# A change to a kernel

A Trainium2 kernel in Tile for eight cores. Each change is traced through the code before it is run; then its result is given, and at the end why.

## The inputs

From the reference program:

~~~python
D_MODEL = 1024
BATCH = 1
SEQ = 256
DEPTH = 4
CHUNK = 64
Q_BLOCK = 128
N_MIXERS = 3
N_FOX = (DEPTH + 2) // 3
N_GLA = (DEPTH + 1) // 3
N_HGRN = DEPTH // 3
EPS = 1e-6
FOX_HEADS = 16
FOX_HEAD_DIM = D_MODEL // FOX_HEADS
FOX_IN = 4 * D_MODEL + FOX_HEADS
GLA_HEADS = 4
GLA_DK = D_MODEL // 2 // GLA_HEADS
GLA_DV = D_MODEL // GLA_HEADS
GLA_RANK = 16
GLA_TAU = 16.0
GLA_IN = 2 * GLA_HEADS * GLA_DK + 2 * D_MODEL + GLA_RANK
HGRN_EXPAND = 128
HGRN_HEADS = D_MODEL // HGRN_EXPAND
HGRN_DV = D_MODEL // HGRN_HEADS
HGRN_IN = 4 * D_MODEL
PEER_HEADS = 8
PEER_NKEYS = 128
PEER_EXPERTS = PEER_NKEYS * PEER_NKEYS
PEER_DQ = 256
PEER_TOPK = 16
PEER_TOKEN_BLOCK = 128
kernel_name = "hybrid_fox_gla_hgrn2_peer_trunk"
_drawn_inputs = setup_float32
def setup_float32(seed: int = 0) -> dict:
    key = jax.random.key(0)
    ks = jax.random.split(key, 24)
    nrm = jax.random.normal
    D = D_MODEL
    f32 = jnp.float32
    return {
        "x": nrm(ks[0], (BATCH, SEQ, D), f32),
        "norm_mix": 1.0 + 0.05 * nrm(ks[1], (DEPTH, D), f32),
        "norm_ffn": 1.0 + 0.05 * nrm(ks[2], (DEPTH, D), f32),
        "fox_w_in": nrm(ks[3], (N_FOX, D, FOX_IN), f32) * D ** -0.5,
        "fox_b_f": 2.0 + 0.5 * nrm(ks[4], (N_FOX, FOX_HEADS), f32),
        "fox_q_gain": 1.0 + 0.05 * nrm(ks[5], (N_FOX, FOX_HEAD_DIM), f32),
        "fox_k_gain": 1.0 + 0.05 * nrm(ks[6], (N_FOX, FOX_HEAD_DIM), f32),
        "fox_w_out": nrm(ks[7], (N_FOX, D, D), f32) * D ** -0.5,
        "gla_w_in": nrm(ks[8], (N_GLA, D, GLA_IN), f32) * D ** -0.5,
        "gla_w_up": nrm(ks[9], (N_GLA, GLA_RANK, GLA_HEADS * GLA_DK), f32) * GLA_RANK ** -0.5,
        "gla_b_alpha": 0.1 * nrm(ks[10], (N_GLA, GLA_HEADS * GLA_DK), f32),
        "gla_out_gain": 1.0 + 0.05 * nrm(ks[11], (N_GLA, GLA_HEADS, GLA_DV), f32),
        "gla_w_out": nrm(ks[12], (N_GLA, D, D), f32) * D ** -0.5,
        "hgrn_w_in": nrm(ks[13], (N_HGRN, D, HGRN_IN), f32) * D ** -0.5,
        "hgrn_lb_logits": 0.5 * nrm(ks[14], (DEPTH, D), f32),
        "hgrn_out_gain": 1.0 + 0.05 * nrm(ks[15], (N_HGRN, HGRN_HEADS, HGRN_DV), f32),
        "hgrn_w_out": nrm(ks[16], (N_HGRN, D, D), f32) * D ** -0.5,
        "peer_w_q": nrm(ks[17], (DEPTH, D, PEER_HEADS * PEER_DQ), f32) * D ** -0.5,
        "peer_sub_keys": nrm(ks[18], (DEPTH, PEER_HEADS, 2, PEER_NKEYS, PEER_DQ // 2), f32) * (PEER_DQ // 2) ** -0.5,
        "peer_u": nrm(ks[19], (DEPTH, PEER_EXPERTS, D), f32) * D ** -0.5,
        "peer_v": nrm(ks[20], (DEPTH, PEER_EXPERTS, D), f32) * (PEER_HEADS * PEER_TOPK) ** -0.5,
    }
def setup_float32(seed=0):
    import zlib
    import numpy as np
    out = dict(_drawn_inputs(seed))
    spreads = {}
    factors = {'fox_k_gain': 2.739}
    for name, (base, spread) in spreads.items():
        noise = np.random.default_rng([zlib.crc32(name.encode()), seed]).standard_normal(out[name].shape)
        drawn = base * np.exp(spread * noise) if base else spread * noise
        out[name] = __import__('jax').numpy.asarray(drawn.astype(out[name].dtype))
    for name, factor in factors.items():
        out[name] = (out[name] * factor).astype(out[name].dtype)
    return out
def setup_inputs():
    return {k: jnp.asarray(v).astype(jnp.bfloat16) for k, v in setup_float32(0).items()}
~~~

## The kernel

This version passes the check below. Parts that the changes do not touch are left out, as marked.

~~~python
from concourse import mybir
import concourse.bass as bass
F32 = mybir.dt.float32
BF = mybir.dt.bfloat16
U32 = mybir.dt.uint32
AF = mybir.ActivationFunctionType
OP = mybir.AluOpType
AX = mybir.AxisListType
ALL = ("core_a", "core_b", "hbm")
EPS = 1e-6
T = 256
GROUPS = [list(range(8))]
# ... lines 13 to 26 left out
def kernel(tc, ins, outs):
    P = bass.MemoryType.PSUM
    with tc.tile_pool(name="cst", bufs=1) as cst, \
         tc.tile_pool(name="act", bufs=1) as act, \
         tc.tile_pool(name="wk", bufs=1) as wk, \
         tc.tile_pool(name="wts", bufs=1) as wts, \
         tc.tile_pool(name="big", bufs=16) as big, \
         tc.tile_pool(name="pa", bufs=4, space=P) as pa, \
         tc.tile_pool(name="pg", bufs=2, space=P) as pg, \
         tc.tile_pool(name="ph", bufs=2, space=P) as ph:
        Trunk(tc, ins, outs, cst, act, wk, wts, big, pa, pg, ph).run()
class Trunk:
    def __init__(self, tc, ins, outs, cst, act, wk, wts, big, pa, pg, ph):
        self.tc, self.nc, self.ins, self.outs = tc, tc.nc, ins, outs
        self.cst, self.act, self.wk, self.wts, self.big = cst, act, wk, wts, big
        self.pa, self.pg, self.ph = pa, pg, ph
        self.act_fence = None
    def acc(self, name):
        return self.pa.tile([128, 512], F32, name=name, tag="a")
    def ps(self, name):
        return self.pg.tile([128, 512], F32, name=name, tag="g")
    def psh(self, name):
        return self.ph.tile([128, 512], F32, name=name, tag="h")
    def after(self, inst, earlier):
        self.tc.add_manual_dep(inst.ins, earlier.ins.name,
                               mybir.DependencyInfo(mybir.DependencyClass.NoSync, mybir.DependencyReason.DATA),
                               reason="act table order")
    def mm(self, *args, **kw):
        self.mark = self.nc.tensor.matmul(*args, **kw)
        return self.mark
    def warm(self, n):
        pt = self.psh("warm")
        for _ in range(n):
            self.mm(pt[:].rearrange("p (a b) -> p a b", a=4), self.ones[:],
                    self.ones[:].rearrange("p (o n) -> p o n", o=1).to_broadcast([128, 4, 128]), start=True, stop=True)
    def hold(self, dma, inst):
        if inst is not None:
            self.tc.add_manual_dep(dma.ins, inst.ins.name,
# ... lines 65 to 67 left out
    def fenced(self, inst):
        if self.act_fence is not None:
            self.after(inst, self.act_fence)
        return inst
    def ln_exp_tables(self, behind=None):
# ... lines 73 to 81 left out
    def allgather(self, out, in_):
        self.xchg(out, in_, repeat="R p f -> S p R f")
    def alltoall(self, out, in_):
        self.xchg(out, in_, rearrange="R p S f -> S p R f")
    def consts(self):
        nc, cst, ins = self.nc, self.cst, self.ins
        t = lambda shape, dt, name: cst.tile(shape, dt, name=name)
        self.idb = t([128, 128], BF, "idb")
# ... lines 90 to 110 left out
        self.epsc = t([128, 1], F32, "epsc")
        nc.vector.memset(self.epsc[:], EPS)
        self.init_h()
        pt = self.ps("nmT")
        ptb = pt[:].bitcast(BF)
# ... lines 116 to 122 left out
        self.idf = t([128, 128], F32, "idf")
        self.after(nc.vector.tensor_copy(self.idf[:], self.idb[:]), self.hl_inst)
        pt2 = self.ps("smT")
        ptb = pt2[:].bitcast(BF)
        nc.tensor.transpose(ptb[:, 0:16], smr[:], self.idb[0:16, 0:16])
        self.sm = t([128, 16], F32, "smf")
        nc.vector.tensor_copy(self.sm[:], ptb[:, 0:16])
        self.bf = t([128, 4], F32, "bff")
        self.after(nc.vector.tensor_copy(self.bf[:], bfr[:]), self.hl_inst)
        nc.vector.tensor_scalar(self.sm[:, 0:2], self.sm[:, 0:2], 0.125, None, OP.mult)
        self.ones64 = t([128, 128], BF, "ones64")
# ... lines 134 to 136 left out
        self.ntri = t([128, 256], BF, "ntri")
        nc.gpsimd.memset(self.ntri[:], -1.0)
        nc.gpsimd.affine_select(out=self.ntri[:], in_=self.ntri[:], compare_op=OP.is_ge, fill=0.0,
                                base=0, pattern=[[1, 256]], channel_multiplier=-1)
        self.nmask = t([128, 128], BF, "nmask")
        nc.gpsimd.memset(self.nmask[:], 0.0)
        nc.gpsimd.affine_select(out=self.nmask[:], in_=self.nmask[:], compare_op=OP.is_ge, fill=-1e30,
# ... lines 144 to 151 left out
        for hi in range(2):
            nc.gpsimd.affine_select(out=e64[32 * hi:32 * hi + 32], in_=e64[32 * hi:32 * hi + 32], compare_op=OP.is_ge, fill=0.0,
                                    base=0, pattern=[[1, 128]], channel_multiplier=-4)
            nc.gpsimd.affine_select(out=e64[32 * hi:32 * hi + 32], in_=e64[32 * hi:32 * hi + 32], compare_op=OP.is_ge, fill=0.0,
# ... lines 156 to 159 left out
        mk = nc.vector.tensor_reduce(out=self.mask4[:], in_=self.idf[:].rearrange("p (b r) -> p r b", r=4), axis=AX.X, op=OP.add)
        self.after(mk, self.hl_inst)
    def load_x(self):
        nc = self.nc
        xs = self.wts.tile([128, 8, 1024], BF, name="xs", tag="w_out", bufs=1)[0:32, 0, :]
        nc.sync.dma_start(out=xs, in_=self.ins["x"][0])
        self.hL = self.act.tile([128, 8, 32], F32, name="hL")
        self.xs = xs
    def rows(self, w):
        return w.rearrange("(k j) n -> j k n", j=128)
    def cols(self, out, w, start, n):
        self.hold(self.nc.sync.dma_start(out=out, in_=self.rows(w)[:, :, bass.ds(start, n)]), self.w_gate)
    def load_mixer(self, l):
        nc, ins, pid = self.nc, self.ins, self.pid
        m, j = l % 3, l // 3
        w = self.wts.tile([128, 8, 640], BF, name="w_in", tag="w_in", bufs=1)
        wf = self.wts.tile([128, 8, 16], BF, name="w_f", tag="w_f", bufs=1)
# ... lines 177 to 183 stand in the diff
            hd = pid // 2
            self.cols(wf[:, :, 0:16], src, 3072, 16)
            self.cols(w[:, :, 0:128], src, hd * 128, 128)
            self.cols(w[:, :, 128:256], src, 512 + hd * 128, 128)
            self.cols(w[:, :, 256:384], src, 1024 + pid * 128, 128)
            self.cols(w[:, :, 384:512], src, 1024 + (hd * 4 + 1 - pid) * 128, 128)
            self.cols(w[:, :, 512:640], src, 2048 + pid * 128, 128)
        else:
            src = ins["hgrn_w_in"][0]
            for i in (1, 0, 2, 3):
                self.cols(w[:, :, i * 128:(i + 1) * 128], src, 1024 * i + pid * 128, 128)
        return w, wf
    def load_route(self, l):
        nc, ins = self.nc, self.ins
        wq = self.wts.tile([128, 8, 256], BF, name="w_q", tag="w_q", bufs=1)
        self.hold(nc.sync.dma_start(out=wq[:], in_=self.rows(ins["peer_w_q"][l])), self.w_gate)
        sk = self.wts.tile([128, 2, 128], BF, name="sk", tag="sk", bufs=1)
        nc.sync.dma_start(out=sk[:], in_=ins["peer_sub_keys"][l, 0].rearrange("s k d -> k s d"))
        self.sk = sk
        return wq
    def rsqrt_mean(self, ssq, n, name):
# ... lines 205 to 207 left out
        self.fenced(nc.scalar.activation(r[:, 0:w], ssq, AF.Ln, bias=self.epsc[:, 0:1], scale=1.0 / n))
        nc.scalar.activation(r[:, 0:w], r[:, 0:w], AF.Exp, scale=-0.5)
        return r
    def projT(self, out, w, hn):
        o = out.rearrange("p (r l) -> p r l", r=8)
        for k in range(8):
            i = self.mm(o, w[:, k, :], hn[:, :, k, :], start=(k == 0), stop=(k == 7))
            if k == 0:
                self.first = i if self.first is None else self.first
    def proj(self, out, w, hn, g):
        for k in range(8):
            self.mm(out, hn[:, k, g * 128:(g + 1) * 128], w[:, k, :], start=(k == 0), stop=(k == 7))
    def sigmoid(self, x, name):
        s = self.log_sigmoid(x, [128, T], name)
        self.nc.scalar.activation(s[:], s[:], AF.Exp)
        return s
    def log_sigmoid(self, x, shape, name):
        nc = self.nc
        e = self.wk.tile(shape, F32, name=name + "e", tag="lse")
        nc.scalar.activation(e[:], x, AF.Abs)
        self.fenced(nc.scalar.activation(e[:], e[:], AF.Exp, scale=-1.0))
        nc.scalar.activation(e[:], e[:], AF.Ln, bias=1.0)
# ... lines 230 to 309 stand in the diff
    def linattn(self, q, k, C, vt, nv, scale, logk=None):
        nc = self.nc
        c4 = C[:].rearrange("p (c t) -> p c t", c=4)
        mid = c4[:, :, 31:32]
        dq = self.wk.tile([128, 4, 64], F32, name="dq", tag="dq")
        nc.vector.tensor_tensor(dq[:], c4, mid.to_broadcast([128, 4, 64]), OP.subtract)
        self.fenced(nc.scalar.activation(dq[:], dq[:], AF.Exp))
        qt = self.wk.tile([128, T], BF, name="qt", tag="qt")
        nc.vector.scalar_tensor_tensor(qt[:], q, scale, dq[:].rearrange("p c t -> p (c t)"), OP.mult, OP.mult)
        if logk is not None:
            W, lb = logk
            mb = self.wk.tile([128, 4, 1], F32, name="mb", tag="mb")
            nc.vector.tensor_scalar(mb[:], mid, lb, None, OP.add)
        kts = []
        for i in range(4):
            n = 64 * (i + 1)
            kt = self.wk.tile([128, T], BF, name="kt", tag="kt", bufs=4)
            if logk is not None:
                nc.scalar.activation(kt[:, 0:n], W[:, 0:n], AF.Exp, bias=mb[:, i, :], scale=-1.0)
            else:
                ek = self.wk.tile([128, T], F32, name="ek", tag="ek", bufs=2)
                nc.scalar.activation(ek[:, 0:n], C[:, 0:n], AF.Exp, bias=C[:, 64 * i + 31:64 * i + 32], scale=-1.0)
                nc.vector.tensor_tensor(kt[:, 0:n], k[:, 0:n], ek[:, 0:n], OP.mult)
            kts.append(kt)
        outs = [self.acc(f"lo{b}") for b in range(nv)]
        for i in range(4):
            ts = slice(64 * i, 64 * i + 64)
            n = 64 * (i + 1)
            pp = self.ps("pp")
            pt = self.wk.tile([128, 2, 64], BF, name="pt", tag="pt", bufs=2)
            blocks = [(0, min(n, 128))] + ([(1, n - 128)] if n > 128 else [])
            for sb, rows in blocks:
                self.mm(pp[0:rows, sb * 64:sb * 64 + 64], kts[i][:, sb * 128:sb * 128 + rows], qt[:, ts],
                                 start=True, stop=True)
                diag = sb == i // 2
                if not diag:
                    nc.scalar.copy(pt[0:rows, sb, :], pp[0:rows, sb * 64:sb * 64 + 64])
                else:
                    msk = self.m00[:] if rows == 64 else self.m01[:]
                    nc.vector.tensor_tensor(pt[0:rows, sb, :], pp[0:rows, sb * 64:sb * 64 + 64], msk, OP.mult)
            for b in range(nv):
# ... lines 351 to 356 stand in the diff
        ss = self.ps("sso")
        for x, o in enumerate(os_):
            sq = self.wk.tile([128, T], BF, name="sqo", tag="sqo")
            nc.scalar.activation(sq[:], o, AF.Square)
            self.mm(ss[:, 0:T], self.ones[:], sq[:], start=(x == 0), stop=(x == len(os_) - 1))
        r = self.rsqrt_mean(ss[:, 0:T], n, "ro")
        gs = self.wk.tile([128, T], F32, name="gs", tag="gs")
        nc.vector.tensor_tensor(gs[:], gate, sg[:], OP.mult)
        nc.vector.scalar_tensor_tensor(gs[:], gs[:], gain, r[:], OP.mult, OP.mult)
        o = self.wk.tile([128, T], BF, name="o", tag="o")
        nc.vector.tensor_tensor(o[:], os_[0], gs[:], OP.mult)
        return o
    def gla(self, hn, w, wf):
# ... lines 370 to 376 stand in the diff
        self.projT(pqk[:, 0:T], w[:, :, 0:128], hn)
        pla = self.ps("pla")
        self.mm(pla[:, 0:T], self.wup[:], low[:], start=True, stop=True)
        xa = self.wk.tile([128, T], F32, name="xa", tag="xa")
        nc.vector.tensor_scalar(xa[:], pla[:, 0:T], self.sm[:, 6:7], None, OP.add)
        la = self.log_sigmoid(xa[:], [128, T], "la")
        nc.vector.tensor_scalar(la[:], la[:], 1.0 / 16.0, None, OP.mult)
        C = self.wk.tile([128, T], F32, name="C", tag="C")
        nc.vector.tensor_tensor_scan(C[:], self.onesr[:], la[:], 0.0, OP.mult, OP.add)
        self.projT(pqk[:, T:2 * T], w[:, :, 128:256], hn)
        hc = self.contiguous(hn)
        pv = self.ps("pv2")
        vt = self.wk.tile([128, 2, 256], BF, name="vt2", tag="vt2")
        for g in range(2):
            self.proj(pv[:, g * 256:(g + 1) * 256], w[:, :, 256:512], hc, g)
        nc.scalar.copy(vt[:].rearrange("p g f -> p (g f)"), pv[:])
        os_ = self.linattn(pqk[:, 0:T], pqk[:, T:2 * T], C, vt, 2, 128 ** -0.5)
        pr = self.psh("pr")
        self.projT(pr[:, 0:T], w[:, :, 512:640], hn)
        sg = self.sigmoid(pr[:, 0:T], "sg")
        return self.outnorm(os_, 256, self.sm[:, 4:5], pr[:, 0:T], sg)
    def hgrn(self, hn, w):
# ... lines 399 to 405 stand in the diff
        ls = self.log_sigmoid(f[:], [128, T], "ls")
        gt = self.wk.tile([128, T], F32, name="gt", tag="gs")
        nc.scalar.activation(gt[:], ls[:], AF.Exp)
        nc.scalar.activation(gt[:], gt[:], AF.Ln, bias=self.lb[:, 0:1], scale=self.lb[:, 1:2])
        C = self.wk.tile([128, T], F32, name="C", tag="C")
        nc.vector.tensor_tensor_scan(C[:], self.onesr[:], gt[:], 0.0, OP.mult, OP.add)
        W = self.wk.tile([128, T], F32, name="W", tag="xa")
        nc.vector.tensor_tensor(W[:], f[:], ls[:], OP.subtract)
        nc.vector.tensor_tensor(W[:], W[:], C[:], OP.add)
        hc = self.contiguous(hn)
        pv = self.ps("pv")
        vt = self.wk.tile([128, 2, 128], BF, name="vt", tag="vt")
        for g in range(2):
            self.proj(pv[:, g * 128:(g + 1) * 128], w[:, :, 256:384], hc, g)
        nc.scalar.copy(vt[:].rearrange("p g f -> p (g f)"), pv[:, 0:256])
        os_ = self.linattn(pqf[:, 0:T], None, C, vt, 1, 128 ** -0.5, (W, self.lb[:, 2:3]))
        pr = self.psh("pr")
        self.projT(pr[:, 0:T], w[:, :, 384:512], hn)
        sg = self.sigmoid(pr[:, 0:T], "sg2")
        return self.outnorm(os_, 128, self.sm[:, 5:6], pr[:, 0:T], sg)
    def outproj(self, o, wout, row):
        nc = self.nc
        og = self.act.tile([128, 8, 32], BF, name="og", tag="og")
        self.alltoall(og[:], o[:].rearrange("p (s l) -> p s l", s=8))
        self.fill(3, self.layer)
        self.norm_begin(row)
        for h in range(2):
            py = self.ps("pyo")
            for k in range(4 * h, 4 * h + 4):
                for r in range(8):
                    i = self.mm(py[:, (k % 4) * 32:(k % 4 + 1) * 32], wout[:, r, k * 128:(k + 1) * 128], og[:, r, :],
                                     start=(k % 4 == 0 and r == 0), stop=(k % 4 == 3 and r == 7))
                    if k == r == 0:
                        self.reach(("out", self.layer), i)
            nc.vector.tensor_tensor(self.hL[:, 4 * h:4 * h + 4], self.hL[:, 4 * h:4 * h + 4],
                                    py[:, 0:128].rearrange("p (k l) -> p k l", k=4), OP.add)
            self.norm_piece(4 * h, 4 * h + 4)
        return self.norm_end()
    def route(self, sp, g, behind=None):
        nc, wk = self.nc, self.wk
        sp4 = sp[:, g * 256:(g + 1) * 256].rearrange("p (t k) -> p t k", t=2)
        mx = wk.tile([128, 2], F32, name="rmx", tag="rmx", bufs=2)
# ... lines 448 to 499 left out
    def gates(self, slr, g):
        nc, wk, act = self.nc, self.wk, self.act
# ... lines 502 to 511 left out
        O = wk.tile([128, 8, 128], BF, name="O", tag="O", bufs=2)
# ... lines 513 to 515 left out
        self.rep_first[g] = None
        for vp in range(2):
# ... lines 518 to 522 left out
            for x in range(4):
                v, ty, xs = 2 * vp + x // 2, x % 2, slice(x * 128, x * 128 + 128)
                last = self.fenced(nc.scalar.activation(e1[:, xs], rep[:, xs], AF.Exp, bias=scr[:, v, 1 - ty, 1:2]))
            for vv in range(2):
                v = 2 * vp + vv
                D = wk.tile([128, 2, 128], BF, name="D", tag="D", bufs=4)
                for ty in range(2):
                    xs = slice((2 * vv + ty) * 128, (2 * vv + ty + 1) * 128)
                    nc.vector.scalar_tensor_tensor(D[:, ty], rep[:, xs], scr[:, v, 1 - ty, 0:1], e1[:, xs], OP.is_ge, OP.mult)
                for w in range(4):
                    P = slice(32 * w, 32 * w + 32)
                    vs = slice(v * 128, (v + 1) * 128)
                    self.mm(gp[w][:, vs], D[P, 0, :], O[P, 2 * v + 1, :], start=True, stop=False, tile_position=(32 * w, 0))
                    self.gp_last[g] = self.mm(gp[w][:, vs], O[P, 2 * v, :], D[P, 1, :], start=False, stop=True, tile_position=(32 * w, 0))
        gs = act.tile([128, 128, 16], BF, name="gs", tag="gs", bufs=2)
        cp = None
        for w in range(4):
            dst = gs[:, :, 4 * w:4 * w + 4].rearrange("p x l -> p l x")
# ... lines 541 to 543 left out
            else:
                cp = nc.scalar.copy(dst, src)
        gr = act.tile([128, 8, 16, 16], BF, name="gr", tag="gr", bufs=2)
        self.alltoall(gr[:].rearrange("p r i l -> p r (i l)"), gs[:].rearrange("p (c i) l -> p c (i l)", c=8))
        return gr, last, cp
    def peer(self, l, hn, wq, skT):
        nc, wk = self.nc, self.wk
        sp = self.scores(hn, wq, skT)
        slr = [self.route(sp, 0)]
        slr.append(self.route(sp, 1, self.route_last))
        self.w_gate = self.first
        if 0 < l < 3:
            self.out_w[l + 1] = self.load_out(l + 1)
        self.reach(("route", l), self.first)
        gr = [None, None]
        self.rep_first, self.rep_last, self.gp_last = [None, None], [None, None], [None, None]
# ... lines 560 to 566 stand in the diff
            ub = self.UT[l][e][:].bitcast(BF).rearrange("p (k e) -> p k e", k=8)
            for k in range(8):
# ... lines 569 to 575 stand in the diff
            if e < 12:
                nc.scalar.copy(out, src)
            else:
                gl = nc.scalar.activation(out, src, AF.Gelu)
                self.after(gl, last_cp)
                self.after(gl, last_exp)
        if l < 3:
            self.mix[l + 1] = self.load_mixer(l + 1)
        self.reach(("y", l), self.w_gate)
        for x in range(3):
            i = nc.scalar.activation(he[:, 4 * x:4 * x + 4], he[:, 4 * x:4 * x + 4], AF.Gelu)
            self.after(i, last_cp if x else last_exp)
            self.after(gl, i)
# ... lines 589 to 595 stand in the diff
        if l < 3:
            self.norm_begin(l + 1)
        pend = []
        for x in range(4):
            n, V = self.V[l, x]
            V = V[:].rearrange("p (e d) -> p e d", e=16)
            py = self.acc("py")
            for e in range(16):
                for a in range(2):
                    self.mm(py[:, a * T:(a + 1) * T], V[:, e, a * 128:(a + 1) * 128], he[:, e].rearrange("p g r l -> p (g r l)"),
                                     start=(e == 0 and a == 0), stop=(e == 15 and a == 1))
            self.used[n] = True
            self.pump()
            ys = self.act.tile([128, 8, 2, 32], BF, name="ys", tag="ys", bufs=4)
            for a in range(2):
                (nc.scalar.copy if a else nc.vector.tensor_copy)(
                    ys[:, :, a, :].rearrange("p s (g l) -> p g s l", g=2),
                    py[:, a * T:(a + 1) * T].rearrange("p (g s l) -> p g s l", g=2, s=8))
# ... lines 614 to 636 stand in the diff
        ptb = pt[:].bitcast(BF)
        for k in range(8):
            nc.tensor.transpose(ptb[:, k * 32:(k + 1) * 32], self.xs[:, k * 128:(k + 1) * 128], self.idb[0:32, 0:32])
        nc.vector.tensor_copy(self.hL[:].rearrange("p k l -> p (k l)"), ptb[:, 0:256])
    def contiguous(self, hn):
        hc = self.act.tile([128, 8, 8, 32], BF, name="hc", tag="slr", bufs=2)
        for g in range(2):
            self.nc.vector.tensor_copy(hc[:, :, 4 * g:4 * g + 4, :], hn[:, 4 * g:4 * g + 4].rearrange("p r k l -> p k r l"))
        return hc[:].rearrange("p k r l -> p k (r l)")
    def late_consts(self):
        nc, cst = self.nc, self.cst
# ... lines 648 to 652 left out
        nc.gpsimd.affine_select(out=self.m01[:], in_=self.m01[:], compare_op=OP.is_ge, fill=0.0,
# ... lines 654 to 656 left out
        nc.gpsimd.affine_select(out=self.m00[:], in_=self.m00[:], compare_op=OP.is_ge, fill=0.0,
                                base=0, pattern=[[1, 64]], channel_multiplier=-1)
        lg = self.sm[:, 8:12]
        mx = t([128, 1], F32, "lbm")
        nc.vector.tensor_reduce(out=mx[:], in_=lg, axis=AX.X, op=OP.max)
        ex = t([128, 4], F32, "lbe")
        nc.vector.tensor_scalar(ex[:], lg, mx[:, 0:1], None, OP.subtract)
        sme = t([128, 1], F32, "lbs")
        self.fenced(nc.scalar.activation(ex[:], ex[:], AF.Exp))
        nc.vector.tensor_reduce(out=sme[:], in_=ex[:], axis=AX.X, op=OP.add)
        nc.vector.reciprocal(sme[:], sme[:])
        self.lb = t([128, 3], F32, "lb")
        nc.vector.tensor_tensor(self.lb[:, 0:1], ex[:, 1:2], ex[:, 2:3], OP.add)
        nc.vector.tensor_tensor(self.lb[:, 0:1], self.lb[:, 0:1], sme[:], OP.mult)
        nc.vector.tensor_scalar(self.lb[:, 1:2], self.lb[:, 0:1], -1.0, 1.0, OP.mult, OP.add)
        self.fenced(nc.scalar.activation(self.lb[:, 2:3], self.lb[:, 1:2], AF.Ln))
    def flip_keys(self):
        nc = self.nc
        pt = self.psh("skT")
        ptb = pt[:].bitcast(BF)
        for s in range(2):
            nc.tensor.transpose(ptb[:, s * 128:(s + 1) * 128], self.sk[:, s], self.idb[:])
        skT = self.wts.tile([128, 2, 128], BF, name="skT", tag="skT", bufs=1)
        nc.vector.tensor_copy(skT[:].rearrange("p s k -> p (s k)"), ptb[:, 0:256])
        return skT
    def ring_start(self):
        self.RING = 6
# ... lines 684 to 689 left out
    def pump(self):
        nc = self.nc
        while self.loaded < len(self.seq):
            n = self.loaded
            if n >= self.RING and not self.used[n - self.RING]:
# ... lines 695 to 699 left out
            gate = self.stages[stage]
            raw = self.big.tile([128, 4096], BF, name="raw" + kind, tag="raw", bufs=self.RING)
            if kind == "u":
                self.hold(nc.sync.dma_start(out=raw[:].rearrange("p (e d) -> p e d", e=4),
                                            in_=self.ins["peer_u"][l][i * 512:(i + 1) * 512, :].rearrange("(e p) d -> p e d", p=128)), gate)
                self.flips += [(n, l, i, e, raw) for e in range(4)]
            else:
                self.hold(nc.sync.dma_start(out=raw[:].rearrange("p (e d) -> p e d", e=16),
                                            in_=self.ins["peer_v"][l][:, i * 256:(i + 1) * 256].rearrange("(e p) d -> p e d", p=128)), gate)
                self.V[l, i] = (n, raw)
            self.loaded += 1
    def stage_of(self, kind, l, i):
# ... lines 712 to 718 stand in the diff
    def reach(self, stage, inst):
        self.stages[stage] = inst
        self.pump()
    def fill(self, count, layer=9, behind=None):
        nc = self.nc
        done = 0
        while count and self.flips and self.flips[0][1] <= layer:
            n, l, i, e, raw = self.flips.pop(0)
            pt = self.psh("uT")
            ptb = pt[:].bitcast(BF)
            for k in range(8):
                tr = nc.tensor.transpose(ptb[:, k * 128:(k + 1) * 128], raw[:, e * 1024 + k * 128:e * 1024 + (k + 1) * 128], self.idb[:])
                if k == 0:
                    for m in (self.mark, behind):
                        if m is not None:
                            self.after(tr, m)
            ut = self.big.tile([128, 512], F32, name="ut", tag="ut", bufs=16)
            (nc.scalar.copy if e % 2 else nc.vector.tensor_copy)(ut[:], pt[:])
            self.UT.setdefault(l, []).append(ut)
            if e == 3:
                self.used[n] = True
                self.pump()
            count -= 1
            done += 1
        return done
    def norm_begin(self, row):
        self.row = row
        self.sq = self.wk.tile([128, 8, 32], BF, name="sq", tag="sq")
        self.hg = self.wk.tile([128, 8, 32], F32, name="hg", tag="hg")
        self.ss = self.acc("ss")
    def norm_piece(self, a, b):
        nc = self.nc
        nc.scalar.activation(self.sq[:, a:b], self.hL[:, a:b], AF.Square)
        nc.vector.tensor_tensor(self.hg[:, a:b], self.hL[:, a:b],
                                self.gain[:, self.row, a:b].rearrange("p (k o) -> p k o", o=1).to_broadcast([128, b - a, 32]), OP.mult)
        for k in range(a, b):
            self.mm(self.ss[:, 0:32], self.ones[:], self.sq[:, k, :], start=(k == 0), stop=(k == 7))
    def norm_end(self):
        nc = self.nc
        r = self.rsqrt_mean(self.ss[:, 0:32], 1024, "rstd")
        hl = self.wk.tile([128, 8, 32], BF, name="hl", tag="hl")
        self.hl_inst = nc.vector.tensor_tensor(hl[:], self.hg[:], r[:, 0:32].rearrange("p (o t) -> p o t", o=1).to_broadcast([128, 8, 32]), OP.mult)
        hn = self.act.tile([128, 8, 8, 32], BF, name="hn", tag="hn")
        self.allgather(hn[:].rearrange("p r k l -> p r (k l)"), hl[:].rearrange("p k l -> p (k l)"))
        return hn
    def scores(self, hn, wq, skT):
        nc, wk = self.nc, self.wk
        pq = self.ps("rq")
        for s in range(2):
            self.projT(pq[:, s * T:(s + 1) * T], wq[:, :, s * 128:(s + 1) * 128], hn)
        qT = wk.tile([128, 2, 2, 128], BF, name="rqT", tag="sqqk")
        for s in range(2):
            (nc.scalar.copy if s else nc.vector.tensor_copy)(
                qT[:, s].rearrange("p g (r u) -> p r g u", r=8),
                pq[:, s * T:(s + 1) * T].rearrange("p (r g u) -> p r g u", r=8, g=2))
        sp = self.ps("rs")
        for g in range(2):
            for ty in range(2):
# ... lines 777 to 791 stand in the diff
        nc, ins = self.nc, self.ins
        wo = ins[("fox_w_out", "gla_w_out", "hgrn_w_out")[l % 3]][l // 3]
        wout = self.wts.tile([128, 8, 1024], BF, name="w_out", tag="w_out", bufs=1)
        for x in range(4):
            self.hold(nc.sync.dma_start(out=wout[:, 2 * x:2 * x + 2],
                                        in_=wo[x * 256:(x + 1) * 256].rearrange("(r p) d -> p r d", p=128)),
                      gates[x] if gates else self.w_gate)
        return wout
    def run(self):
        nc = self.nc
        self.pid = nc.sync.partition_id()
        self.mix, self.rt, self.out_w = {}, {}, {}
        self.layer = 0
        self.w_gate = self.first = self.mark = None
        self.ln_exp_tables()
        self.load_x()
        self.mix[0] = self.load_mixer(0)
        self.ring_start()
        self.consts()
        hn = self.hn0
        self.pump()
        for l in range(4):
# ... lines 814 to 820 stand in the diff
            elif m == 1:
                o = self.gla(hn, w, wf)
            else:
                o = self.hgrn(hn, w)
# ... lines 825 to 832 stand in the diff
~~~

## The check

Each version is built for the chip and then run in the instruction-level simulator with its race detector on. The run must end, and the outputs must be finite and agree with the reference within bounds. A version can fail by a data race, a semaphore race, a deadlock, NaN or inf, wrong values, a read of memory that it has not written, or a refusal by the build. The simulator fills memory that was never written with NaN and refuses most reads of bytes that still belong to an earlier tile. Tile gives a tile its slot at its first write; tiles of one tag take their slots in the order in which the code first writes them, while other ready work may be reordered; a deadlock over slots is found when the kernel is built. The race detector takes semaphore waits and drains, with what follows from them, as order. Queue order serves between TensorE's matmuls and transposes, except in the row-tile case below; on another engine it does not order a compute instruction's write after an earlier compute instruction's read, whatever the distance. It also counts as data races, when nothing orders them, two engines on one PSUM bank and 32-partition quadrant, reads included; two matmuls from different row tiles of one tiling mode into one bank and quadrant; and two Pool instructions in which different Q7 cores both read or both write the same 16 partitions, the cores being counted from each operand's start partition. A wait on an engine's compute instruction covers its earlier compute instructions. Most reads of SBUF or PSUM bytes last written under another tensor's name are refused, padding included.

## Change 1, to the kernel above

~~~diff
--- before.py
+++ after.py
@@ -177,7 +177,7 @@
         if m == 0:
             src = ins["fox_w_in"][j]
             self.cols(wf[:, :, 0:2], src, 4096 + pid * 2, 2)
-            for i in range(4):
+            for i in range(4 if l else 2):
                 self.cols(w[:, :, i * 128:(i + 1) * 128], src, 1024 * i + pid * 128, 128)
         elif m == 1:
             src = ins["gla_w_in"][0]
@@ -230,80 +230,94 @@
         o = self.wk.tile(shape, F32, name=name, tag="lso")
         nc.vector.scalar_tensor_tensor(o[:], x, 0.0, e[:], OP.min, OP.subtract)
         return o
-    def begun(self):
+    def begun(self, w):
         l = self.layer
-        self.reach(("mix", l), self.first)
         self.w_gate = self.first
         if l == 0:
+            for i in (2, 3):
+                self.cols(w[:, :, i * 128:(i + 1) * 128], self.ins["fox_w_in"][0], 1024 * i + self.pid * 128, 128)
+        self.reach(("mix", l), self.first)
+        if l == 0:
             self.out_w[l] = self.load_out(l)
-        self.rt[l] = self.load_route(l)
+            self.rt[l] = self.load_route(l)
     def fox(self, hn, w, wf, j):
         nc = self.nc
         pq = self.acc("pq")
-        self.projT(pq[:, 0:T], w[:, :, 0:128], hn)
-        self.begun()
-        self.projT(pq[:, T:2 * T], w[:, :, 128:256], hn)
-        hc = self.contiguous(hn)
-        pf = self.ps("pf")
-        for g in range(2):
-            self.proj(pf[:, 2 * g:2 * g + 2], wf[:, :, 0:2], hc, g)
-        sq = self.wk.tile([128, 2 * T], BF, name="sqqk", tag="sqqk")
-        nc.scalar.activation(sq[:], pq[:], AF.Square)
+        sq = self.wk.tile([128, 2, T], BF, name="sqqk", tag="sqqk")
         ss = self.ps("ssqk")
-        self.mm(ss[:], self.ones64[:], sq[:], start=True, stop=True)
-        xf = self.wk.tile([128, 2, 2], F32, name="xf", tag="xf")
-        nc.vector.tensor_tensor(xf[:], pf[:, 0:4].rearrange("p (g h) -> p g h", g=2),
-                                self.bf[:, 2 * j:2 * j + 2].rearrange("p (o h) -> p o h", o=1).to_broadcast([128, 2, 2]), OP.add)
-        lf = self.log_sigmoid(xf[:], [128, 2, 2], "lf")
-        lh = self.wk.tile([128, 2, 2, 2], BF, name="lh", tag="lh")
-        nc.vector.tensor_copy(lh[:, 0], lf[:])
-        nc.vector.tensor_tensor(lh[:, 1], lf[:], lh[:, 0], OP.subtract)
-        rq = self.wk.tile([128, 2 * T], F32, name="rqk", tag="O", bufs=2)
-        self.fenced(nc.scalar.activation(rq[:], ss[:], AF.Ln, bias=self.epsc[:, 0:1], scale=1.0 / 64))
-        nc.scalar.activation(rq[:], rq[:], AF.Exp, scale=-0.5)
+        rq = self.wk.tile([128, 2, T], F32, name="rqk", tag="O", bufs=2)
         qk = self.wk.tile([128, 2, T], BF, name="qk", tag="qk")
         for i in range(2):
-            nc.vector.scalar_tensor_tensor(qk[:, i, :], pq[:, i * T:(i + 1) * T], self.sm[:, 2 * i + j:2 * i + j + 1],
-                                           rq[:, i * T:(i + 1) * T], OP.mult, OP.mult)
-        po = self.acc("po")
-        vt = self.wk.tile([128, 2, 128], BF, name="vt", tag="vt")
-        sg = None
+            v = pq[:, i * T:(i + 1) * T]
+            self.projT(v, w[:, :, i * 128:(i + 1) * 128], hn)
+            if i == 0:
+                self.begun(w)
+            nc.scalar.activation(sq[:, i], v, AF.Square)
+            self.mm(ss[:, i * T:(i + 1) * T], self.ones64[:], sq[:, i], start=True, stop=True)
+            self.fenced(nc.scalar.activation(rq[:, i], ss[:, i * T:(i + 1) * T], AF.Ln, bias=self.epsc[:, 0:1], scale=1.0 / 64))
+            nc.scalar.activation(rq[:, i], rq[:, i], AF.Exp, scale=-0.5)
+            nc.vector.scalar_tensor_tensor(qk[:, i], v, self.sm[:, 2 * i + j:2 * i + j + 1], rq[:, i], OP.mult, OP.mult)
+            if i == 0:
+                hc = self.contiguous(hn)
+                pf = self.ps("pf")
+                for g in range(2):
+                    self.proj(pf[:, 2 * g:2 * g + 2], wf[:, :, 0:2], hc, g)
+                xf = self.wk.tile([128, 2, 2], F32, name="xf", tag="xf")
+                nc.vector.tensor_tensor(xf[:], pf[:, 0:4].rearrange("p (g h) -> p g h", g=2),
+                                        self.bf[:, 2 * j:2 * j + 2].rearrange("p (o h) -> p o h", o=1).to_broadcast([128, 2, 2]), OP.add)
+                lf = self.log_sigmoid(xf[:], [128, 2, 2], "lf")
+                lh = self.wk.tile([128, 2, 2, 2], BF, name="lh", tag="lh")
+                nc.vector.tensor_copy(lh[:, 0], lf[:])
+                nc.vector.tensor_tensor(lh[:, 1], lf[:], lh[:, 0], OP.subtract)
+        p = {}
         for i in (1, 0):
+            nk = 128 * (i + 1)
+            s = self.acc("s")
             for hd in range(2):
                 P = slice(64 * hd, 64 * hd + 64)
-                nk = 128 * (i + 1)
-                s = self.acc("s")
-                self.mm(s[:, 0:nk], qk[P, 0, i * 128:(i + 1) * 128], qk[P, 1, 0:nk], start=True, stop=False)
-                self.mm(s[:, i * 128:nk], self.idb[:], self.nmask[:], start=False, stop=False)
+                o = hd * nk
                 for b in range(i + 1):
                     for x in range(2):
-                        self.mm(s[:, b * 128:nk], lh[:, x, b, hd:hd + 1].to_broadcast([128, 128]),
-                                         self.ntri[:, 0:nk - b * 128], start=False, stop=(b == i and x == 1))
-                mx = self.wk.tile([128, 1], F32, name="mx", tag="mx", bufs=4)
-                nc.vector.tensor_reduce(out=mx[:], in_=s[:, 0:nk], axis=AX.X, op=OP.max, negate=True)
-                p = self.wk.tile([128, 256], BF, name="p", tag="p", bufs=4)
-                sm = self.wk.tile([128, 1], F32, name="psum", tag="psum", bufs=4)
-                nc.scalar.activation(p[:, 0:nk], s[:, 0:nk], AF.Exp, bias=mx[:, 0:1], accum_out=sm[:])
-                nc.vector.reciprocal(sm[:], sm[:])
-                nc.vector.tensor_scalar(p[:, 0:nk], p[:, 0:nk], sm[:, 0:1], None, OP.mult)
-                pt = self.ps("pT")
-                ptb = pt[:].bitcast(BF)
+                        self.mm(s[:, o + b * 128:o + nk], lh[:, x, b, hd:hd + 1].to_broadcast([128, 128]),
+                                self.ntri[:, 0:nk - b * 128], start=(hd == b == x == 0), stop=False)
+                self.mm(s[:, o + i * 128:o + nk], self.idb[:], self.nmask[:], start=False, stop=False)
+                self.mm(s[:, o:o + nk], qk[P, 0, i * 128:(i + 1) * 128], qk[P, 1, 0:nk], start=False, stop=(hd == 1))
+            s3 = s[:, 0:2 * nk].rearrange("p (h k) -> p h k", h=2)
+            mx = self.wk.tile([128, 2], F32, name="mx", tag="mx", bufs=2)
+            nc.vector.tensor_reduce(out=mx[:], in_=s3, axis=AX.X, op=OP.max, negate=True)
+            p[i] = self.wk.tile([128, 2, nk], BF, name=f"p{i}", tag=f"p{i}")
+            sm = self.wk.tile([128, 2], F32, name="psum", tag="psum", bufs=2)
+            for hd in range(2):
+                nc.scalar.activation(p[i][:, hd], s3[:, hd], AF.Exp, bias=mx[:, hd:hd + 1], accum_out=sm[:, hd:hd + 1])
+            nc.vector.reciprocal(sm[:], sm[:])
+            for hd in range(2):
+                nc.vector.tensor_scalar(p[i][:, hd], p[i][:, hd], sm[:, hd:hd + 1], None, OP.mult)
+        pv = self.psh("pv")
+        vt = self.wk.tile([128, 2, 128], BF, name="vt", tag="vt")
+        for g in range(2):
+            self.proj(pv[:, g * 128:(g + 1) * 128], w[:, :, 256:384], hc, g)
+        nc.scalar.copy(vt[:].rearrange("p g f -> p (g f)"), pv[:, 0:256])
+        po = self.acc("po")
+        for i in (1, 0):
+            pt = self.ps("pT")
+            ptb = pt[:].bitcast(BF)
+            for hd in range(2):
                 for kb in range(i + 1):
-                    nc.tensor.transpose(ptb[:, kb * 128:(kb + 1) * 128], p[:, kb * 128:(kb + 1) * 128], self.idb[:])
-                pT = self.wk.tile([128, 256], BF, name="pTs", tag="pTs", bufs=2)
-                nc.vector.tensor_copy(pT[:, 0:nk], ptb[:, 0:nk])
-                if sg is None:
-                    pv = self.psh("pv")
-                    for g in range(2):
-                        self.proj(pv[:, g * 128:(g + 1) * 128], w[:, :, 256:384], hc, g)
-                    nc.scalar.copy(vt[:].rearrange("p g f -> p (g f)"), pv[:, 0:256])
-                    pgt = self.psh("pgt")
-                    self.projT(pgt[:, 0:T], w[:, :, 384:512], hn)
-                    sg = self.sigmoid(pgt[:, 0:T], "sg")
+                    x = (hd * (i + 1) + kb) * 128
+                    nc.tensor.transpose(ptb[:, x:x + 128], p[i][:, hd, kb * 128:(kb + 1) * 128], self.idb[:])
+            pT = self.wk.tile([128, 512], BF, name="pTs", tag="pTs", bufs=2)
+            n = 256 * (i + 1)
+            nc.vector.tensor_copy(pT[:, 0:n], ptb[:, 0:n])
+            for hd in range(2):
+                P = slice(64 * hd, 64 * hd + 64)
                 for kb in range(i + 1):
-                    self.mm(po[P, i * 128:(i + 1) * 128], vt[:, kb, P], pT[:, kb * 128:(kb + 1) * 128],
-                                     start=(kb == 0), stop=(kb == i))
-            self.fill(2, self.layer)
+                    x = (hd * (i + 1) + kb) * 128
+                    self.mm(po[P, i * 128:(i + 1) * 128], vt[:, kb, P], pT[:, x:x + 128],
+                            start=(kb == 0), stop=(kb == i))
+        pgt = self.psh("pgt")
+        self.projT(pgt[:, 0:T], w[:, :, 384:512], hn)
+        sg = self.sigmoid(pgt[:, 0:T], "sg")
+        self.fill(4, self.layer)
         o = self.wk.tile([128, T], BF, name="o", tag="o")
         nc.vector.tensor_tensor(o[:], po[:, 0:T], sg[:], OP.mult)
         return o
@@ -351,6 +365,7 @@
                 for x, (sb, rows) in enumerate(blocks):
                     self.mm(outs[b][:, ts], vt[0:rows, sb, b * 128:(b + 1) * 128], pt[0:rows, sb, :],
                                      start=(x == 0), stop=(x == len(blocks) - 1))
+            self.fill(1, self.layer)
         return [o[:, 0:T] for o in outs]
     def outnorm(self, os_, n, gain, gate, sg):
         nc = self.nc
@@ -370,7 +385,7 @@
         nc = self.nc
         plo = self.ps("plo")
         self.projT(plo[0:16, 0:T], wf[:, :, 0:16], hn)
-        self.begun()
+        self.begun(w)
         low = self.wk.tile([16, T], BF, name="low", tag="low")
         nc.scalar.copy(low[:], plo[0:16, 0:T])
         pqk = self.acc("pqk")
@@ -399,7 +414,7 @@
         nc = self.nc
         pqf = self.acc("pqf")
         self.projT(pqf[:, T:2 * T], w[:, :, 128:256], hn)
-        self.begun()
+        self.begun(w)
         self.projT(pqf[:, 0:T], w[:, :, 0:128], hn)
         f = self.wk.tile([128, T], F32, name="f", tag="xf")
         nc.vector.tensor_copy(f[:], pqf[:, T:2 * T])
@@ -560,7 +575,11 @@
         for g in range(2):
             gr[g], last_exp, last_cp = self.gates(slr[g], g)
         if l == 0:
-            self.out_w[1] = self.load_out(1, self.rep_first[:1] + self.rep_first[1:] * 3)
+            self.out_w[1] = self.load_out(1, [self.rep_first[0]] * 2 + [self.rep_first[1]] * 2)
+        self.reach(("gate", l), self.rep_first[1])
+        if l < 3:
+            self.w_gate = self.rep_first[1]
+            self.rt[l + 1] = self.load_route(l + 1)
         he = wk.tile([128, 16, 2, 8, 16], BF, name="he", tag="he")
         for e in range(16):
             ph = self.psh("ph")
@@ -569,7 +588,7 @@
                 i = self.mm(ph[:, 0:T].rearrange("p (r t) -> p r t", r=8), ub[:, k], hn[:, :, k, :],
                             start=(k == 0), stop=(k == 7))
                 if k == 0:
-                    self.w_gate = i if e == 14 else self.w_gate
+                    self.w_gate = i if e == 13 else self.w_gate
                     for m in {7: self.rep_last[:1], 9: [self.gp_last[0], self.rep_last[1]], 11: self.gp_last[1:]}.get(e, []):
                         self.after(i, m)
             out, src = he[:, e].rearrange("p g r l -> p r g l"), ph[:, 0:T].rearrange("p (r g l) -> p r g l", r=8, g=2)
@@ -589,7 +608,7 @@
         self.ln_exp_tables(gl)
         for g in range(2):
             if g:
-                self.fill(3, behind=self.gp_last[1])
+                self.fill(1, behind=self.gp_last[1])
             for x in range(4):
                 v = he[:, 4 * x:4 * x + 4, g]
                 nc.vector.tensor_tensor(v, v, gr[g][:, :, 4 * x:4 * x + 4, :].rearrange("p r e l -> p e r l"), OP.mult)
@@ -614,23 +633,27 @@
             yr = self.act.tile([128, 8, 64], BF, name="yr", tag="yr", bufs=4)
             self.alltoall(yr[:], ys[:].rearrange("p s a l -> p s (a l)"))
             pend.append((x, yr))
-        for _ in range(3):
-            self.land(*pend.pop(0), l)
-        self.fill(2)
-        self.land(*pend.pop(0), l)
-        return self.norm_end() if l < 3 else None
-    def store(self):
-        nc = self.nc
-        for h in range(2):
-            ob = self.wk.tile([32, 512], BF, name="ob", tag="ek", bufs=2)
-            pt = self.ps("oT")
-            for x in range(4):
-                nc.tensor.transpose(pt[0:32, x * 128:(x + 1) * 128], self.hL[:, 4 * h + x, :], self.idf[:])
-            (nc.scalar.copy if h else nc.vector.tensor_copy)(
-                ob[:], pt[0:32, :])
-            og = self.big.tile([128, 4096], BF, name="ogat", tag="raw", bufs=self.RING)[0:32, :].rearrange("p (r d) -> p r d", r=8)
-            self.allgather(og, ob[:])
-            nc.sync.dma_start(out=self.outs[0][0][:, 512 * h:512 * h + 512].rearrange("(r p) d -> p r d", r=8), in_=og)
+            if l == 3 and x:
+                self.land(pend[x - 1:x], l)
+                self.store(x - 1)
+        if l == 3:
+            self.land(pend[3:], l)
+            self.store(3)
+            return None
+        self.land(pend[:3], l)
+        self.fill(1)
+        self.land(pend[3:], l)
+        return self.norm_end()
+    def store(self, x):
+        nc = self.nc
+        ob = self.wk.tile([32, 256], BF, name="ob", tag="ob", bufs=2)
+        pt = self.ps("oT")
+        for a in range(2):
+            nc.tensor.transpose(pt[0:32, a * 128:(a + 1) * 128], self.hL[:, 2 * x + a, :], self.idf[:])
+        (nc.scalar.copy if x % 2 else nc.vector.tensor_copy)(ob[:], pt[0:32, 0:256])
+        og = self.act.tile([32, 8, 256], BF, name="ogat", tag="gs", bufs=2)
+        self.allgather(og[:], ob[:])
+        nc.sync.dma_start(out=self.outs[0][0][:, 256 * x:256 * x + 256].rearrange("(r p) d -> p r d", r=8), in_=og[:])
     def init_h(self):
         nc = self.nc
         pt = self.ps("xT")
@@ -712,7 +735,7 @@
         if kind == "u":
             if l == 0:
                 return ("start", 0) if i == 0 else ("mix", 0)
-            return ("route", l - 1) if i < 1 else ("y", l - 1)
+            return (("route", 0) if l == 1 else ("gate", l - 1)) if i < 1 else ("y", l - 1)
         if l:
             return ("mix", l)
         return (("mix", 0), ("out", 0), ("route", 0), ("route", 0))[i]
@@ -777,15 +800,17 @@
                 o = (g * 2 + ty) * 128
                 self.mm(sp[:, o:o + 128], qT[:, 1 - ty, g, :], skT[:, 1 - ty, :], start=True, stop=True)
         return sp
-    def land(self, x, yr, l):
+    def land(self, pend, l):
         nc = self.nc
         psu = self.ps("psu")
-        for r in range(8):
-            self.mm(psu[:, 0:64], self.idb[:], yr[:, r, :], start=(r == 0), stop=(r == 7))
-        nc.vector.tensor_tensor(self.hL[:, 2 * x:2 * x + 2], self.hL[:, 2 * x:2 * x + 2],
-                                psu[:, 0:64].rearrange("p (k l) -> p k l", k=2), OP.add)
+        n = len(pend)
+        for i, (x, yr) in enumerate(pend):
+            for r in range(8):
+                self.mm(psu[:, 64 * i:64 * i + 64], self.idb[:], yr[:, r, :], start=(i == 0 and r == 0), stop=(i == n - 1 and r == 7))
+        a, b = 2 * pend[0][0], 2 * pend[-1][0] + 2
+        nc.vector.tensor_tensor(self.hL[:, a:b], self.hL[:, a:b], psu[:, 0:64 * n].rearrange("p (k l) -> p k l", l=32), OP.add)
         if l < 3:
-            self.norm_piece(2 * x, 2 * x + 2)
+            self.norm_piece(a, b)
     def load_uv(self):
         pass
     def load_out(self, l, gates=None):
@@ -814,7 +839,7 @@
             self.layer = l
             w, wf = self.mix[l]
             self.first = None
-            self.warm(8 - 3 * self.fill(3 if l else 0, l))
+            self.warm(max(3, 9 - 3 * self.fill(3 if l else 0, l)))
             m = l % 3
             if m == 0:
                 o = self.fox(hn, w, wf, l // 3)
@@ -825,8 +850,7 @@
             self.first = None
             hn = self.outproj(o, self.out_w[l], 4 + l)
             skT = self.flip_keys()
-            self.warm(8 - 3 * self.fill(16, l))
+            self.warm(max(3, 9 - 3 * self.fill(16, l)))
             if l == 0:
                 self.late_consts()
             hn = self.peer(l, hn, self.rt[l], skT)
-        self.store()
~~~

### Trace

1. Hunks in order.
 - `load_mixer`: layer 0 loads only `w` columns 0:256.
 - `begun(w)`: loads columns 256:512 at layer 0; `load_route` here only at layer 0.
 - `fox`: rewritten. Tags a (`pq`, `s`, `po`), g (`ss`, `pf`, `pT`), h (`pv`, `pgt`); new tags `p1`, `p0`; `pTs` doubles; both heads share one `s` bank.
 - `linattn`: a `fill(1, ...)` per trip. `gla`/`hgrn`: `begun(w)`.
 - `peer`: `reach(("gate", l))`, `load_route(l + 1)`, gate at e == 13, fewer fills; layer 3 lands and stores per quarter.
 - `store(x)`: new `ob` tag, `ogat` moves to act tag `gs`.
 - `stage_of`: first u chunk of layers 2 and 3 waits for `gate`.
 - `land(pend, l)`: several quarters in one `psu`.
 - `run`: warm counts; the final store goes.

2. Columns of `w` at layer 0. Does anything read 256:512 before a write? `range(4 if l else 2)` gives 2 trips at l = 0, columns 0:256. `begun(w)` stands after the i == 0 projection and loads i = 2, 3 into the same tile. The first readers are `self.proj(pv..., w[:, :, 256:384], ...)` and `projT(pgt..., w[:, :, 384:512])`, both later in code, so Tile orders them after the DMAs. At l = 3 four loads run. `self.first` is set by that same `projT` before `begun`, so the gate exists.

3. Projections and norms in `fox`. For i = 0, PE writes `pq[:, 0:256]`; ACT squares it; PE writes `ss[:, 0:256]`; ACT reads that; DVE reads `pq`. For i = 1 PE writes the other half of both banks. Could PE collide with ACT or DVE? All are accesses to one tile each, and Tile serializes same-bank pairs of different engines within a tensor. The second `start=True` in each bank clears bits but not data (the Trainium skill's PSUM page), and the first half is complete. `sq`, `rq`, `qk` halves are each written before being read. Tag `O` has 2048 bytes for `rqk` and for `O` alike.

4. `s`, i = 1: nk = 256, o = 0 then 256, total 512 fp32, exactly one bank. hd 0: b 0, x 0 writes 0:256 with start; x 1 adds; b 1 writes 128:256 twice; nmask 128:256; qk 0:256. hd 1: b 0, x 0 writes 256:512 with start=False. Stale or NaN sum? The only start cleared the written bits of the whole bank on all four quadrants, so those columns overwrite. `outproj` depends on the same rule with `start=(k % 4 == 0 and r == 0)`. For i = 0: nk = 128, columns 0:256, same argument. Adding -1e30 before qk absorbs qk only in masked places, where exp gives 0.

5. Row tiles. `qk[P, 0, ...]` has K = 64: row tile 0 for hd 0, row tile 64 for hd 1, now into one bank and all quadrants. Before, each head had its own `s`. Is this the row-tile race? The skill warns that different row tiles may not access a bank together. The sequence for i = 1 is: qk of hd 0, then four `lh` matmuls with K = 128 and the `nmask` matmul with K = 128, then qk of hd 1. A K = 128 matmul uses all rows, so it shares rows with each qk and is of another tiling mode; queue order holds from qk 0 to it, and from it to qk 1. For i = 0 there are two `lh` and one `nmask` between. They write the same columns region of one tile, in particular columns that qk of hd 1 also writes, so Tile keeps their order before it. hd 0's qk precedes them on a common bank in the queue; both 64-row matmuls are thus separated by a full-array one, provided the order check follows that chain. The old code already put a full `nmask` matmul behind a 64-row qk in one bank. This stays the riskiest spot.

6. Softmax and transposes. `s3` is [128, 2, nk]; reduction over X gives `mx` [128, 2]. `sm` gets both columns through `accum_out` before `reciprocal`. pT: x = (hd * 2 + kb) * 128 reaches 384, last column 512, copy n = 512; for i = 0 x = 0, 128 and n = 256. `pTs` tile holds 512. `po[P, ...]`: K = 128, column tiles 0 and 64 in disjoint quadrants; each group closes before the next start in its quadrants. Values agree.

7. PSUM slots in `fox`: tag a takes pq, s, s, po, four of four; tag g takes ss and pf, and pT waits only for their readers; none of these readers needs pT. Tag h: pv, pgt, uT in turn, each evacuated. No cycle.

8. `fill` in `linattn`: h is free there, since `pr` comes later and `pv` is on g. Its ut slot came from the preceding layer's UT, whose reads precede in code. Its raw chunk was queued at `y` or before. The layer bound keeps it to the current layer. Closed.

9. `load_route(l + 1)`: w_q has one slot; `scores` of layer l read it before. `sk` was transposed by `flip_keys` before `peer`. `self.rt[l]` for l = 1..3 is set in `peer(l - 1)`, guarded by `l < 3`. `rep_first[1]` is already used by `load_out`, so it is an instruction; it needs no weight queued behind it.

10. Ring: u of layer 2 chunk 0 has n = 16 if each layer has four u, then four v; it needs `used[10]`, u chunk 2 of layer 1, set by `outproj`'s `fill(3, self.layer)` before `peer(1)`. `("gate", 1)` is reached after `("mix", 1)` and before `("y", 1)`, so the stages stay monotone. The seq lines are left out.

11. `land(pend[:3])`: columns 0:192, one start, others overwrite cleared bits; a = 0, b = 6, k = 6 of l = 32. Then 6:8, so `norm_piece` gets k = 0 and k = 7 once each. At l = 3, x = 1..3 lands quarters 0..2, then 3 after the loop; each is stored once.

12. `store(x)`: hL rows 2x, 2x + 1 go to output columns 256x. `ogat` [32, 8, 256] bf16 is 4096 bytes, equal to gs. Its slots were released after the layer's all-to-all; x = 2 waits for the output DMA of x = 0. `ob` adds 1024 bytes, pTs 1024, p shrinks 512: small growth. The exchange body is left out; shapes keep the earlier form.

13. `warm(max(3, ...))`: a matmul-only h tile as at layer 0 before; no reader is needed.

14. Weighing: no certain fault. The riskiest new access is the hd 1 qk matmul into the bank of hd 0's, closed by the `lh` and `nmask` full-row matmuls between. A pass is expected, with a PSUM race as the chief alternative.

Verdict before the run: it passes the check (chance of passing: 71 in 100).

### Result

The version failed with a data race.

~~~text
concourse.bass_interp.WorkerRaceCondition: Worker process crashed during simulation: 1 (exit code 1), 2 (exit code 1), 3 (exit code 1), 4 (exit code 1), 5 (exit code 1), 6 (exit code 1), 7 (exit code 1), 8 (exit code 1)
Worker 1 raised bass_rust.PsumBankConflict: PSUM bank conflict (core 0): PE WRITE(s_326) and the earlier PE WRITE(s_326) both use PSUM bank 1, partitions 0-31, and nothing orders them: the earlier instruction is PE instruction #202 and engine PE is only synchronized with PE instructions through #164. PSUM collision: two Tensor Engine matmuls from different row tiles (stationary operands at SBUF partitions 0 and 64, tiling mode 64x128) write the same PSUM bank quadrant (partitions 0-127 and 0-127) without ordering. The PE array runs different row tiles of one tiling mode concurrently; on trn2 t [cut]
Prior Instruction I-332 :  PE Matmult wait:S[DVE_88]>=32 out=[dt.float32@s_326_set:[[512, 128], [1, 256]]] in=[dt.bfloat16@qk_249_set+256:[[512, 64], [1, 256]], dt.bfloat16@qk_249_set+128:[[512, 64], [1, 128]]] start_tensor_calc=False stop_tensor_calc=False tile_size=(64, 128) tile_position=(0, 0) ldweights=False  layer=timed_kernel
Current Instruction I-338 :  PE Matmult out=[dt.float32@s_326_set+256:[[512, 128], [1, 256]]] in=[dt.bfloat16@qk_249_set+33024:[[512, 64], [1, 256]], dt.bfloat16@qk_249_set+32896:[[512, 64], [1, 128]]] start_tensor_calc=False stop_tensor_calc=True tile_size=(64, 128) tile_position=(64, 0) ldweights=False  update:S[PE_88]+=7 layer=timed_kernel
Prior Instruction Traceback:
File "kernel.py", line 37, in kernel
Trunk(tc, ins, outs, cst, act, wk, wts, big, pa, pg, ph).run()
File "kernel.py", line 845, in run
o = self.fox(hn, w, wf, l // 3)
File "kernel.py", line 284, in fox
self.mm(s[:, o:o + nk], qk[P, 0, i * 128:(i + 1) * 128], qk[P, 1, 0:nk
~~~

## Trying a fix

The message names two matmuls into `s_326`, both in PSUM bank 1 on partitions 0-127. The prior I-332 (PE #202) has tile position (0, 0) and writes 256 columns from column 0: the `qk[P, ...]` product of head 0 at i = 1. The current I-338 has position (64, 0) and writes from column 256: head 1's. Between them stand the four `lh` matmuls and the `nmask` one, and PE is synchronized only through #164. Step 5 counted on those five, but queue order gives no order across row tiles of one tiling mode in one bank and quadrant. The fault comes from the change's single `s = self.acc("s")` above `for hd in range(2)`. The message and the traceback are cut. A repair can separate the row tiles by bank, or by a wait or an explicit drain; one bank per head needs no wait. At i = 0 the slip is the same.

~~~diff
--- before.py
+++ after.py
@@ -273,21 +273,20 @@
         for i in (1, 0):
             nk = 128 * (i + 1)
-            s = self.acc("s")
+            s = [self.acc(f"s{hd}") for hd in range(2)]
             for hd in range(2):
                 P = slice(64 * hd, 64 * hd + 64)
-                o = hd * nk
                 for b in range(i + 1):
                     for x in range(2):
-                        self.mm(s[:, o + b * 128:o + nk], lh[:, x, b, hd:hd + 1].to_broadcast([128, 128]),
-                                self.ntri[:, 0:nk - b * 128], start=(hd == b == x == 0), stop=False)
-                self.mm(s[:, o + i * 128:o + nk], self.idb[:], self.nmask[:], start=False, stop=False)
-                self.mm(s[:, o:o + nk], qk[P, 0, i * 128:(i + 1) * 128], qk[P, 1, 0:nk], start=False, stop=(hd == 1))
-            s3 = s[:, 0:2 * nk].rearrange("p (h k) -> p h k", h=2)
+                        self.mm(s[hd][:, b * 128:nk], lh[:, x, b, hd:hd + 1].to_broadcast([128, 128]),
+                                self.ntri[:, 0:nk - b * 128], start=(b == x == 0), stop=False)
+                self.mm(s[hd][:, i * 128:nk], self.idb[:], self.nmask[:], start=False, stop=False)
+                self.mm(s[hd][:, 0:nk], qk[P, 0, i * 128:(i + 1) * 128], qk[P, 1, 0:nk], start=False, stop=True)
             mx = self.wk.tile([128, 2], F32, name="mx", tag="mx", bufs=2)
-            nc.vector.tensor_reduce(out=mx[:], in_=s3, axis=AX.X, op=OP.max, negate=True)
+            for hd in range(2):
+                nc.vector.tensor_reduce(out=mx[:, hd:hd + 1], in_=s[hd][:, 0:nk], axis=AX.X, op=OP.max, negate=True)
             p[i] = self.wk.tile([128, 2, nk], BF, name=f"p{i}", tag=f"p{i}")
             sm = self.wk.tile([128, 2], F32, name="psum", tag="psum", bufs=2)
             for hd in range(2):
-                nc.scalar.activation(p[i][:, hd], s3[:, hd], AF.Exp, bias=mx[:, hd:hd + 1], accum_out=sm[:, hd:hd + 1])
+                nc.scalar.activation(p[i][:, hd], s[hd][:, 0:nk], AF.Exp, bias=mx[:, hd:hd + 1], accum_out=sm[:, hd:hd + 1])
             nc.vector.reciprocal(sm[:], sm[:])
             for hd in range(2):
~~~

Each live `s` bank now takes one 64-row tile position. Tag a sees `pq`, four `s` tiles and `po`, six over four slots: the fifth waits for the readers of `pq`, the sixth for head 0's exp at i = 1, and neither needs a later tile. A reused bank is ordered through those readers. The remaining risk is what layer 0's early stop hid: the new `store`, the earlier route loads and the ring. That leaves a pass more likely than not. Chance of passing: 77 in 100.

The patched version passed the check.

The run confirms that, with a tile per head for each `i`, no row-tile conflict or slot deadlock is left; the patched version was not run on a chip. The patch cures the fault. It gives up the shared bank and the joint reduction: tag a now takes six tiles where the change took four, and `tensor_reduce` runs per head. The printed `gates` already gives each row tile its own `gp[w]`.

## Why change 1 failed

The check's statement decides it: queue order serves between TensorE instructions "except in the row-tile case below", two matmuls from different row tiles of one tiling mode into one bank and quadrant, whatever columns the two write. Before the change each head called `self.acc("s")` for itself, which kept the row tiles apart.

Chip: unclear. The Trainium skill's PSUM page measures unordered writes of this kind as error 1004 or wrong sums; no run here shows whether full-array matmuls in between keep them apart on a chip.

The trace in hindsight. Step 5 found the exact pair and closed it wrongly: "both 64-row matmuls are thus separated by a full-array one, provided the order check follows that chain". That proviso was the question, and it was left untested. The intervening matmuls were counted correctly, but nothing printed makes a full-array matmul count as a wait.

The claim that Tile keeps the order adds nothing: between two TensorE instructions it relies on the queue. The comparison with the old `nmask` behind a 64-row matmul also misses, since those are of different tiling modes, while the two `qk` matmuls are different row tiles of one mode. Step 14 repeated the closure.

Step 4 holds on the written bits, but those settle the values and not the order of the two row tiles.

To carry over. When a change merges per-head PSUM tiles, list each matmul's stationary start partition: two matmuls from different row tiles of one tiling mode, such as 64-row ones at partitions 0 and 64, that write one bank and quadrant need separate banks or a wait or an explicit drain between them, and full-array matmuls between them did not count as order for this check.
